# A change to a kernel

A Trainium2 kernel in raw Bass. Each change is traced through the code before it is run; then its result is given, and at the end why.

## The inputs

From the reference program:

~~~python
D_MODEL = 1024
BATCH = 1
SEQ = 1024
DEPTH = 2
DEC_BATCH = 8
DEC_SEQ = 16
PAST_LEN = 256
CHUNK = 64
META = 16
N_HEADS = 16
HEAD_DIM = 64
N_KV_A = 2
WINDOW = 128
WIN_CHUNKS = WINDOW // CHUNK
N_KV_B = 1
N_IDX_HEADS = 8
IDX_DIM = 64
TOPK_MAX = 256
Q_BLOCK = 128
D_FF = 2816
CONV_W = 3
NUM_BUCKETS = 32
MAX_DISTANCE = 128
EPS = 1e-6
N_A = (DEPTH + 1) // 2
N_B = DEPTH // 2
QKV_A = (N_HEADS + 2 * N_KV_A) * HEAD_DIM
QKV_B = (N_HEADS + 2 * N_KV_B) * HEAD_DIM
IN_B = QKV_B + N_IDX_HEADS * IDX_DIM + IDX_DIM + N_IDX_HEADS
SPLIT_B = (N_HEADS * HEAD_DIM, (N_HEADS + N_KV_B) * HEAD_DIM, QKV_B,
           QKV_B + N_IDX_HEADS * IDX_DIM, QKV_B + N_IDX_HEADS * IDX_DIM + IDX_DIM)
kernel_name = "hybrid_swa_sink_dsa_convffn_stream_step"
_drawn_inputs = setup_inputs
def setup_inputs(seed: int = 0) -> dict:
    key = jax.random.key(seed)
    ks = jax.random.split(key, 32)
    f32 = jnp.float32
    nbuf = min(WINDOW, PAST_LEN)
    def nrm(k, shape, scale=1.0):
        return jax.random.normal(k, shape, f32) * scale
    return {
        "x_prompt": nrm(ks[0], (BATCH, SEQ, D_MODEL)),
        "x_sample": nrm(ks[1], (DEC_BATCH, DEC_SEQ, D_MODEL)),
        "cache_meta_k_a": nrm(ks[2], (N_A, DEC_BATCH, META, N_KV_A, HEAD_DIM)),
        "cache_meta_v_a": nrm(ks[3], (N_A, DEC_BATCH, META, N_KV_A, HEAD_DIM)),
        "cache_win_k_a": nrm(ks[4], (N_A, DEC_BATCH, nbuf, N_KV_A, HEAD_DIM)),
        "cache_win_v_a": nrm(ks[5], (N_A, DEC_BATCH, nbuf, N_KV_A, HEAD_DIM)),
        "cache_meta_k_b": nrm(ks[6], (N_B, DEC_BATCH, META, N_KV_B, HEAD_DIM)),
        "cache_meta_v_b": nrm(ks[7], (N_B, DEC_BATCH, META, N_KV_B, HEAD_DIM)),
        "cache_k_b": nrm(ks[8], (N_B, DEC_BATCH, PAST_LEN, N_KV_B, HEAD_DIM)),
        "cache_v_b": nrm(ks[9], (N_B, DEC_BATCH, PAST_LEN, N_KV_B, HEAD_DIM)),
        "cache_kidx_b": nrm(ks[10], (N_B, DEC_BATCH, PAST_LEN, IDX_DIM)),
        "state_conv": nrm(ks[11], (DEPTH, DEC_BATCH, CONV_W - 1, D_FF)),
        "meta_tokens": nrm(ks[12], (META, D_MODEL)),
        "rpe_table": nrm(ks[13], (NUM_BUCKETS, N_HEADS), 0.5),
        "g_attn": 1.0 + nrm(ks[14], (DEPTH, D_MODEL), 0.01),
        "g_ffn": 1.0 + nrm(ks[15], (DEPTH, D_MODEL), 0.01),
        "g_final": 1.0 + nrm(ks[16], (D_MODEL,), 0.01),
        "w_qkv_a": nrm(ks[17], (N_A, D_MODEL, QKV_A), D_MODEL ** -0.5),
        "sinks_a": nrm(ks[18], (N_A, N_HEADS), 0.5),
        "w_o_a": nrm(ks[19], (N_A, N_HEADS * HEAD_DIM, D_MODEL), (N_HEADS * HEAD_DIM) ** -0.5),
        "w_in_b": nrm(ks[20], (N_B, D_MODEL, IN_B), D_MODEL ** -0.5),
        "w_o_b": nrm(ks[21], (N_B, N_HEADS * HEAD_DIM, D_MODEL), (N_HEADS * HEAD_DIM) ** -0.5),
        "w_gate": nrm(ks[22], (DEPTH, D_MODEL, D_FF), D_MODEL ** -0.5),
        "w_up": nrm(ks[23], (DEPTH, D_MODEL, D_FF), D_MODEL ** -0.5),
        "conv_w": nrm(ks[24], (DEPTH, CONV_W, D_FF), CONV_W ** -0.5),
        "conv_b": nrm(ks[25], (DEPTH, D_FF), 0.01),
        "w_down": nrm(ks[26], (DEPTH, D_FF, D_MODEL), D_FF ** -0.5),
    }
def setup_inputs(seed=0):
    import zlib
    import numpy as np
    out = dict(_drawn_inputs(seed))
    spreads = {}
    factors = {'g_attn': 2.943, 'g_ffn': 2.876, 'g_final': 5.714, 'sinks_a': 7.798, 'conv_b': 3.336}
    for name, (base, spread) in spreads.items():
        noise = np.random.default_rng([zlib.crc32(name.encode()), seed]).standard_normal(out[name].shape)
        drawn = base * np.exp(spread * noise) if base else spread * noise
        out[name] = __import__('jax').numpy.asarray(drawn.astype(out[name].dtype))
    for name, factor in factors.items():
        out[name] = (out[name] * factor).astype(out[name].dtype)
    return out
~~~

## The kernel

This version passes the check below. Parts that the changes do not touch are left out, as marked.

~~~python
from contextlib import ExitStack
import numpy as np
import concourse.bass as bass
from concourse import mybir
F32 = mybir.dt.float32
F32R = mybir.dt.float32r
I32 = mybir.dt.int32
I16 = mybir.dt.int16
U16 = mybir.dt.uint16
BF16 = mybir.dt.bfloat16
ALU = mybir.AluOpType
ACT = mybir.ActivationFunctionType
P = 128
D_MODEL = 1024
SEQ = 1024
META = 16
DEC_BATCH = 8
DEC_SEQ = 16
# ... lines 19 to 22 left out
HD = 64
# ... lines 24 to 32 left out
BIG = 1e30
KT = D_MODEL // P
FT = D_FF // P
SAMPLE = DEC_BATCH * DEC_SEQ
MAIN = META + SEQ
T = MAIN + SAMPLE + 2
NCH = 3
# ... lines 40 to 44 left out
BAND = 2 * P
FLEN = 384
SUB = DEC_BATCH * (2 + DEC_SEQ)
CW = META + BAND
# ... lines 49 to 79 left out
def build(nc, a, out):
    with ExitStack() as ctx:
        def sem(name):
            return ctx.enter_context(nc.semaphore(name))
# ... lines 84 to 104 left out
        ident = sb("ident", [P, P])
# ... lines 106 to 111 left out
        eps = sb("eps", [P, 1])
        cs = sb("conv_ctx", [P, FT, 18])
        sinkn = sb("sink_neg", [P, HEADS])
        small = sb("small", [P, 64])
# ... lines 116 to 124 left out
        R = rreg["rms_scale"]
# ... lines 126 to 145 left out
        x12 = region(
            2 * FULL,
            [("xh", [P, KT, T], F32R), ("xl", [P, KT, T], F32R)],
            [("x_in", [P, 9, D_MODEL], F32), ("m_in", [META, D_MODEL], F32)],
            [("ca", [P, HEADS // 2, 2 * CW], F32), ("vtok", [P, QT, P], F32), ("vmeta", [META, P], F32),
             ("ktok", [P, 3, P], F32), ("xa", [P, 3, 548], F32),
# ... lines 152 to 158 left out
        XH, XL = x12["xh"], x12["xl"]
        first = XL[:, :, META + 512:META + 512 + 288].bitcast(F32)
        x3 = region(
            FULL,
            [("q", [P, KT, T], F32)],
            [("crow", [20, 2, D_FF], F32), ("grow", [5, D_MODEL], F32), ("tab", [BUCKETS, HEADS], F32),
             ("bsel", [BUCKETS, FLEN], F32)],
            [("oh", [P, KT, T], F32R)],
            [("gu_hi", [P, 2, T], F32R), ("gu_lo", [P, 2, T], F32R), ("ctx_rows", [18, D_FF], F32)],
            [("rl2", [P, 1024], F32), ("rl3", [P, 1024], F32), ("kit_s", [P, DEC_BATCH, PAST], F32),
             ("ki_new", [P, 4, 2, P], F32), ("rl_s", [P, 4, 272], F32), ("skip_q", [P, 6 * T - 6208], F32),
# ... lines 170 to 173 left out
        x4 = region(
            4 * (3 * T + 1024) + 96,
            [("ga", [P, GA], F32), ("ac", [P, GA], F32), ("gb", [P, T], F32)],
            [("sq0", [P, T], F32), ("sq1", [P, T], F32), ("acc", [P, T], F32)],
            [("skip_t0", [P, T], F32), ("skip_t1", [P, T], F32), ("skip_t2", [P, T], F32), ("brow", [HEADS, FLEN], F32)],
            [("kt0", [P, T], F32), ("kt1", [P, T], F32), ("vf", [P, T], F32),
             ("kts_a", [P, 2, 160], F32), ("sbias_a", [P, 2, 160], F32), ("ri_a", [P, 2, 2, HD], F32)],
            [("skip_k", [P, 2 * T], F32), ("pta_v", [P, 2, 512], F32)],
            [("sbias_b", [P, 2, 288], F32), ("ptb_x", [P, 512], F32), ("skip_p1", [P, T - 1088], F32), ("skip_kt", [P, T], F32),
             ("xb2", [P, XBW], F32)],
            [("kit", [P, T], F32), ("kt2", [P, T], F32), ("ki_old", [P, 4, 2, P], F32),
             ("ki_spare", [P, T - 1024], F32), ("rl1", [P, 1024], F32)],
            [("skip_k0", [P, T], F32), ("kit2", [P, T], F32)],
# ... lines 187 to 193 left out
        with ExitStack() as st:
            ps = [psum(f"ps_gemm{i}", [P, NCH, 512], st) for i in range(2)]
        psum("ps_region", [P, 6 * 512])
        tb = [psum(f"ps_tr{i}", [P, 512]) for i in range(2)]
# ... lines 198 to 200 left out
        x_in = [sem(f"x_in{i}") for i in range(10)]
        dve_setup = sem("dve_setup")
        pe_tr = sem("pe_transposed")
        tr_out = [sem("tr_out_dve"), sem("tr_out_act")]
# ... lines 205 to 207 left out
        mm_done = sem("gemm_done")
        evac = [sem("gemm_out0"), sem("gemm_out1")]
        xh_done = sem("x_hi_done")
        xl_done = sem("x_lo_done")
# ... lines 212 to 217 stand in the diff
        ss_out = sem("square_mean_root_out")
        r_done = sem("rms_scale_done")
        rs_out = sem("final_roots_out")
# ... lines 221 to 233 left out
        for kind, c0, n in proj_a:
# ... lines 235 to 242 left out
        chunk_src = dict(enumerate(chunks))
        for i, (kind, c0, n) in enumerate(proj_b):
# ... lines 245 to 247 left out
        J_PA = 0
        J_WOA = J_PA + len(proj_a)
# ... lines 250 to 254 left out
        def last_job(c):
            def after_norm(base, i):
                return base + i
            if c < C_WOA:
                return after_norm(J_PA, c)
# ... lines 260 to 284 left out
        G_X = 21
# ... lines 286 to 555 left out
        def ffn_act(act, copy, l, j0):
            def tile(F, u, i, ju, jd):
# ... lines 558 to 563 left out
                copy(x3["gu_hi"][:, u, :], x4["gb"][:]).then_inc(guh_done, 1)
# ... lines 565 to 573 left out
        def ffn_dve(dve, l, j0):
# ... lines 575 to 609 left out
            def gate(F, u, j, i):
# ... lines 611 to 635 left out
            dve.memset(gb[:, T - 2:T], 0.0).then_inc(pad_ga, 1)
# ... lines 637 to 643 left out
            def take_ctx(gi0):
                for gi in (gi0, gi0 + 1):
# ... lines 646 to 648 left out
                    dve.tensor_copy(x3["ctx_rows"][:, 4 * gi * P:4 * gi * P + n], tb[g % 2][0:18, 0:n]).then_inc(tr_out[g % 2], 1)
# ... lines 650 to 723 left out
        def stream_bank(b):
            return po if b % 2 == 0 else tb[0]
# ... lines 726 to 734 left out
        def _(sp):
# ... lines 736 to 743 left out
            def load_ffn(l, c0):
                gate, up = a["w_gate"][l], a["w_up"][l]
# ... lines 746 to 748 left out
                for c, w, f in ((0, gate, 0), (1, up, 0), (2, gate, 1), (3, up, 1)):
                    one(c0 + c, w_cols(w, f * P, P), c0 + c - 1)
                with sp.Fori(0, FT // 2 - 1) as i:
                    f = 2 * i + 2
                    srcs = [gate[:, bass.ds(f * P, P)], None, None, up[:, bass.ds(f * P, P)],
                            gate[:, bass.ds(f * P + P, P)], up[:, bass.ds(f * P + P, P)]]
                    for k, src in enumerate(srcs):
# ... lines 756 to 763 left out
            def store_ctx(l, g0):
                sp.wait_ge(tr_out[0], (g0 + 7) // 2)
                sp.wait_ge(tr_out[1], (g0 + 6) // 2)
                rows = x3["ctx_rows"]
                sp.dma_start(out[11][l, 0], rows[0:2, :]).then_inc(ctx_out, 16)
                sp.dma_start(out[17][l].rearrange("b w f -> (b w) f"), rows[2:18, :]).then_inc(ctx_out, 16)
            sp.dma_start(ident[:], a["c_ident"]).then_inc(ident_in, 16)
# ... lines 771 to 780 stand in the diff
                sp.dma_start(x3["crow"][0:16, l, :], a["state_conv"][l].rearrange("b w f -> (b w) f")).then_inc(const_in, 16)
                sp.dma_start(x3["crow"][16:19, l, :], a["conv_w"][l]).then_inc(const_in, 16)
                sp.dma_start(x3["crow"][19:20, l, :], a["conv_b"][l:l + 1]).then_inc(const_in, 16)
# ... lines 784 to 799 left out
            sp.wait_ge(tr_out[1], 12)
            sp.dma_start(bias_dram.rearrange("h p f -> h p f"), x4["brow"][:].unsqueeze(1).to_broadcast([HEADS, P, FLEN])).then_inc(bias_out, 16)
            j = J_PA
# ... lines 803 to 827 left out
            sp.wait_ge(tr_out[0], (G_KV_A + 3) // 2 + (G_KV_A + 3) % 2)
            sp.wait_ge(tr_out[1], (G_KV_A + 4) // 2)
# ... lines 830 to 882 left out
            sp.wait_ge(mm_done, J_PB)
            sp.dma_start(x3["to_stream"][:], a["c_to_stream"]).then_inc(tos_in, 16)
            def load_ki(b):
# ... lines 886 to 892 stand in the diff
                load_w(c)
            sp.wait_ge(evac[J_PB % 2], J_PB // 2 + 1)
            sp.dma_start(x4["kit2"][64:128, :], x4["kit"][0:64, :]).then_inc(ki_dup, 16)
            for par in range(2):
                g = G_KI + par
                sp.wait_ge(tr_out[g % 2], g // 2 + 1)
# ... lines 899 to 923 left out
            for g in range(G_KV_B + 1, G_KV_B + 3):
                sp.wait_ge(tr_out[g % 2], g // 2 + 1)
            kvtok = hreg["kvtok"]
            for kv, (ip, im, isam) in enumerate(((6, 9, 14), (7, 10, 15))):
# ... lines 928 to 963 left out
            for c in range(C_WOB + 3, C_FFB):
                if c == C_WOB + 5:
                    sp.wait_ge(p_mul, 2 * NU)
                    for m in range(KT):
                        sp.dma_start(h[:, m, :], park_dram[:, m * T:(m + 1) * T]).then_inc(back[m], 16)
# ... lines 969 to 972 left out
            sp.dma_start(x12["gfin"][:], bass.AP(tensor=gf.tensor, offset=0, ap=[[0, P], [1, D_MODEL]])).then_inc(gf_in, 16)
            store_ctx(1, G_CTX_B)
            for tt in range(9):
                g = G_FIN + 9 + tt
                sp.wait_ge(tr_out[g % 2], g // 2 + 1)
                sp.wait_ge(fin_scaled, tt + 1)
                dst = out[0][0, P * tt:P * (tt + 1), :] if tt < 8 else out[1].rearrange("b t d -> (b t) d")
                sp.dma_start(dst, x12["yt"][:, tt, :]).then_inc(stores, 16)
# ... lines 981 to 983 left out
        def _(pool):
# ... lines 985 to 990 left out
                pool.tensor_tensor(wlo[c % 3][:, :, 0:n], raw[c % 2][:, :, 0:n],
                                   whi[c % 3][:, :, 0:n].bitcast(F32), ALU.subtract).then_inc(w_split, 1)
            def add_squares(m):
# ... lines 994 to 1002 stand in the diff
                    split(c)
                    if c in (c0 - 4, c0 - 2, c0):
                        add_one(m, c - c0 + 5)
# ... lines 1006 to 1021 left out
            def split_output(layer, i):
# ... lines 1023 to 1033 left out
                pool.tensor_tensor(dst(XL), o, dst(OH).bitcast(F32), ALU.subtract).then_inc(p_out, 1)
# ... lines 1035 to 1053 left out
            def add_stream_masks(i):
# ... lines 1055 to 1057 left out
                if b >= 0:
                    pool.wait_ge(mask_in, 16 * 8 * (b + 1))
                    pool.wait_ge(p_red, RED[1][STREAM_AT[b - 1]]["end"])
                    pool.tensor_tensor(rreg["comb_s"][:, :, 0:272], x4["sbias_b"][:, :, 0:272],
                                       hreg["mask_s"][:].unsqueeze(1).to_broadcast([P, 2, 272]), ALU.add).then_inc(p_comb, 1)
                else:
                    pool.tensor_copy(rreg["comb_s"][:, :, 256:272], x4["sbias_b"][:, :, 256:272]).then_inc(p_comb, 1)
            def add_masks(i):
# ... lines 1066 to 1077 left out
                if t == 0:
                    pool.tensor_copy(comb[:, BAND:BAND + 2 * META].rearrange("p (a n) -> p a n", a=2), two[:, :, P - META:P])
                    dst = comb[:, P:P + 320].rearrange("p (a n) -> p a n", a=2)[:, :, 0:P]
                    bias, mask = two[:, :, P:BAND], mask_b(0)[:, META:META + P]
                else:
                    dst = bass.AP(tensor=comb.tensor, offset=comb.offset, ap=[list(comb.ap[0]), [BAND + 2 * META, 2], [1, BAND]])
                    bias, mask = two, mask_b(t)[:, META + far_keys(t):META + far_keys(t) + BAND]
                pool.tensor_tensor(dst, bias, mask.unsqueeze(1).to_broadcast([P, 2, mask.shape[1]]), ALU.add).then_inc(p_comb, 1)
# ... lines 1086 to 1102 left out
            def scale_rows(i):
                j = J_PB + i
                pool.wait_ge(evac[j % 2], j // 2 + 1)
                dst = x4["kt2"][:] if i == 5 else q[:, i - 6, :]
# ... lines 1107 to 1113 stand in the diff
                pool.memset(m01[:], 0.0).then_inc(masks, 1)
                for c in range(6):
                    pool.memset(hreg["scm"][:, sc_off[c + 2]:sc_off[c + 2] + META], 0.0).then_inc(masks, 1)
# ... lines 1117 to 1121 left out
            for i, (kind, c0, n) in enumerate(proj_b):
# ... lines 1123 to 1125 left out
                if i == 4:
                    pool.wait_ge(tos_in, 16)
                    pool.wait_ge(wi_in, 16 * IDX_HEADS)
                    pool.tensor_tensor(x3["to_stream"][:], x3["to_stream"][:],
                                       x3["wi_rows"][:].unsqueeze(2).to_broadcast([P, DEC_BATCH, P]), ALU.mult).then_inc(tos_scaled, 1)
# ... lines 1131 to 1163 left out
        def _(pe):
            def tr_free(g):
                if g >= 2:
                    pe.wait_ge(tr_out[g % 2], g // 2)
            def gemm(c, j, x_hi, x_lo, n=P, gate=None, between=None, l=0, frees_low=False):
                pe.wait_ge(w_split, c + 1)
                if j >= 2:
                    pe.wait_ge(evac[j % 2], j // 2)
                wh, wl = whi[c % 3], wlo[c % 3]
                x0, ch = X0[l], CHL[l]
                if gate is not None:
                    for k in range(KT):
                        pe.wait_ge(xh_done, gate + k + 1)
                        for w in (wh, wl):
                            for m in range(NCH):
                                pe.matmul(ps[j % 2][0:n, m, 0:ch], w[:, k, 0:n], x_hi[:, k, x0 + m * ch:x0 + (m + 1) * ch],
                                          start=(k == 0 and w is wh), stop=False)
                    for k in range(KT):
                        pe.wait_ge(xl_done, low_count(gate // KT, k))
                        for m in range(NCH):
                            mm = pe.matmul(ps[j % 2][0:n, m, 0:ch], wh[:, k, 0:n], x_lo[:, k, x0 + m * ch:x0 + (m + 1) * ch],
                                           start=False, stop=(k == KT - 1))
                    mm.then_inc(mm_done, 1)
                    return
                for k in range(KT):
                    for w, x in ((wh, x_hi), (wh, x_lo), (wl, x_hi)):
                        for m in range(NCH):
                            mm = pe.matmul(ps[j % 2][0:n, m, 0:ch], w[:, k, 0:n], x[:, k, x0 + m * ch:x0 + (m + 1) * ch],
                                           start=(k == 0 and w is wh and x is x_hi), stop=(k == KT - 1 and w is wl))
                        if between is not None and x is x_lo:
                            between(k)
                        if frees_low and x is x_lo:
# ... lines 1196 to 1207 stand in the diff
                guh, gul = x3["gu_hi"], x3["gu_lo"]
                x0, ch = X0[m // 2], CHL[m // 2]
                gemm(c0, j0, XH, XL, gate=8 * m, l=m // 2)
                square_sum(m, G_END_A if m == 1 else G_END_B)
                for k in range(1, 4):
                    gemm(c0 + k, j0 + k, XH, XL, l=m // 2)
                def job(c, j, i, n_it):
# ... lines 1215 to 1219 left out
                    for k in range(KT):
                        for w, x in ((wh, XH), (wh, XL), (wl, XH)):
                            for m_ in range(NCH):
                                mm = pe.matmul(ps[j % 2][:, m_, 0:ch], w[:, k, :], x[:, k, x0 + m_ * ch:x0 + (m_ + 1) * ch],
                                               start=(k == 0 and w is wh and x is XH), stop=(k == KT - 1 and w is wl))
                    mm.then_inc(mm_done, 1)
                def down(c, j, i, f_done):
# ... lines 1227 to 1230 left out
                    for m_ in range(KT):
                        pe.wait_ge(evac[(j + m_) % 2], (j + m_) // 2 + 6 * i)
                        pe.nop(nofuse=True)
                        for u in range(2):
                            wh, wl = whi[(c + u) % 3], wlo[(c + u) % 3]
                            for w, x in ((wh, guh), (wh, gul), (wl, guh)):
                                for i_ in range(NCH):
# ... lines 1238 to 1291 left out
            def prompt(layer, lead, scores, keys, values, meta_values):
# ... lines 1293 to 1313 left out
                def products(g):
# ... lines 1315 to 1323 left out
                    bank, slot = out_bank(layer, i), pt_slot(layer, g["v"])
# ... lines 1325 to 1345 left out
                    if not layer and u["b"] is not None and u["b"] >= 0:
# ... lines 1347 to 1349 left out
                        for h in range(KV_A):
                            c = slice(HD * h, HD * (h + 1))
                            pe.matmul(bank[HD * r:HD * (r + 1), c], x12["sa_v"][:, s2, c], slot[:, HD * h:HD * (h + 1)],
                                      start=True, stop=False)
                            mm = pe.matmul(bank[HD * r:HD * (r + 1), c], x12["sa_vc"][:, s2, c],
# ... lines 1355 to 1375 left out
            for k in range(KT):
                mm = pe.transpose(tb[0][:, k * 5:(k + 1) * 5], x3["grow"][:, k * P:(k + 1) * P], ident[0:5, 0:5])
            mm.then_inc(pe_tr, 1)
            for g in range(1, G_X):
                tt, kk = divmod(g - 1, 2)
                if kk == 0:
                    pe.wait_ge(x_in[tt], 16)
                tr_free(g)
                for i in range(4):
                    k = 4 * kk + i
                    if tt < 9:
                        mm = pe.transpose(tb[g % 2][:, i * P:(i + 1) * P], x12["x_in"][:, tt, k * P:(k + 1) * P], ident[:])
                    else:
                        mm = pe.transpose(tb[g % 2][:, i * META:(i + 1) * META], x12["m_in"][:, k * P:(k + 1) * P], ident[0:META, 0:META])
                mm.then_inc(pe_tr, 1)
            def constants():
                pe.wait_ge(const_in, 16 * N_CONST)
                for l in range(2):
                    g = G_X + l
                    tr_free(g)
                    for f in range(FT):
                        mm = pe.transpose(tb[g % 2][:, f * 20:(f + 1) * 20], x3["crow"][:, l, f * P:(f + 1) * P], ident[0:20, 0:20])
                    mm.then_inc(pe_tr, 1)
# ... lines 1399 to 1412 stand in the diff
            pe.wait_ge(evac[j % 2], j // 2 + 1)
            for gi in range(2):
                g = G_KV_A + gi
                tr_free(g)
                for i in range(4):
                    mm = pe.transpose(tb[g % 2][:, i * P:(i + 1) * P], x4["vf"][:, cols(4 * gi + i)], ident[:])
# ... lines 1419 to 1421 left out
            pe.transpose(tb[g % 2][:, 0:P], x4["vf"][:, 0:P], ident[:])
            pe.transpose(tb[g % 2][:, P:2 * P], x4["vf"][:, MAIN:MAIN + SAMPLE], ident[:]).then_inc(pe_tr, 1)
            g = G_KV_A + 3
            tr_free(g)
            for i, c in enumerate((cols(QT - 1), slice(MAIN, MAIN + SAMPLE), slice(0, P))):
                for kv in range(KV_A):
                    mm = pe.transpose(tb[g % 2][:, i * P + kv * HD:i * P + (kv + 1) * HD], kt_a(kv)[64:128, c], ident[64:128, 64:128])
            mm.then_inc(pe_tr, 1)
            def keys_a(g):
# ... lines 1431 to 1434 left out
                for kv in range(KV_A):
                    d = slice(HD * kv, HD * (kv + 1))
                    for src, rows, c in ((x12["sa_k"], P, 0), (x12["sa_kc"], 32, P)):
                        for p in range(2):
                            mm = pe.matmul(tb[j % 2][HD * p:HD * (p + 1), 160 * kv + c:160 * kv + c + rows],
                                           src[0:rows, b % 2, d], ident[0:rows, 0:rows], start=True, stop=True)
# ... lines 1441 to 1474 left out
            pe.wait_ge(tr_out[0], (G_END_A + 1) // 2)
            pe.wait_ge(tr_out[1], G_END_A // 2)
# ... lines 1477 to 1483 left out
            for m_ in range(KT):
                gemm(C_WOA + m_, J_WOA + m_, OH, XL, frees_low=m_ == KT - 1)
            ffn(C_FFA, J_FFA, 1, 0, G_CTX_A)
# ... lines 1487 to 1493 stand in the diff
                tr_free(g)
                for i, tt in enumerate((range(0, 5), range(5, 9))[par]):
                    c = cols(tt) if tt < 8 else slice(MAIN, MAIN + SAMPLE)
                    mm = pe.transpose(tb[g % 2][:, 72 * i:72 * (i + 1)], x4["kit"][0:72, c], ident[0:72, 0:72])
                mm.then_inc(pe_tr, 1)
            def cached(b):
# ... lines 1500 to 1502 left out
                for i in range(2):
                    mm = pe.transpose(tb[g % 2][:, P * i:P * (i + 1)], ki_cached(b)[:, i, :], ident[:])
                mm.then_inc(pe_tr, 1)
            gemm(C_PB + 2, J_PB + 2, XH, XL, between=cached)
# ... lines 1507 to 1515 left out
            def mixed(j):
                m0, m1 = ((0, MIX), (MIX, MIXED))[j - J_MIX]
                def some(k):
                    if k == 0:
                        pe.wait_ge(evac[(j - 1) % 2], (j - 1) // 2 + 1)
                        if j == J_MIX:
                            pe.wait_ge(ki_dup, 16)
                            for g in (G_KIS + DEC_BATCH - 2, G_KIS + DEC_BATCH - 1):
                                pe.wait_ge(tr_out[g % 2], g // 2 + 1)
                    for m in range(m0 + k * (m1 - m0) // KT, m0 + (k + 1) * (m1 - m0) // KT):
                        index_chunk(m)
                gemm(C_PB + j - J_PB, j, XH, XL, between=some)
# ... lines 1528 to 1534 left out
            def stream_products(b):
                if b >= 2:
                    pe.wait_ge(ix_srelu, b - 1)
                bank = stream_bank(b)
# ... lines 1539 to 1564 left out
            for gi in range(3):
# ... lines 1566 to 1569 left out
                if gi:
                    pe.wait_ge(tr_out[(g - 1) % 2], (g - 1) // 2 + 1)
                for i in range(4 if gi < 2 else 2):
                    tt = 4 * gi + i
# ... lines 1574 to 1648 left out
            pe.wait_ge(tr_out[0], (G_END_B + 1) // 2)
            pe.wait_ge(tr_out[1], G_END_B // 2)
# ... lines 1651 to 1659 left out
            for m_ in range(KT):
                gemm(C_WOB + m_, J_WOB + m_, OH, XL, l=1, frees_low=m_ == KT - 1)
# ... lines 1662 to 1664 left out
            def turn_final(gi):
                g = G_FIN + gi
                kk, tt = divmod(gi, 9)
                c = cols(tt) if tt < 8 else slice(MAIN, MAIN + SAMPLE)
                tr_free(g)
                for i in range(4):
                    mm = pe.transpose(tb[g % 2][:, P * i:P * (i + 1)], h[:, 4 * kk + i, c], ident[:])
# ... lines 1672 to 1679 stand in the diff
                mm = pe.matmul(far[0][:, tt:tt + 1], x4["sq0"][:, c], mean_w[:, 0:1], start=False, stop=True)
            mm.then_inc(mm_done, 1)
            for gi in range(3, 18):
                turn_final(gi)
        def take_rows(eng, copy, g):
            eng.wait_ge(pe_tr, g + 1)
            bank = tb[g % 2]
            if g == 0:
                src, dst = bank[:, 0:40].rearrange("p (k n) -> p k n", k=KT), gT[:]
            elif g < G_X:
                tt, kk = divmod(g - 1, 2)
                if tt < 9:
                    c = cols(tt) if tt < 8 else slice(MAIN, MAIN + SAMPLE)
                    src, dst = bank[:, :].rearrange("p (k n) -> p k n", k=4), h[:, 4 * kk:4 * kk + 4, c]
                else:
                    src = bank[:, 0:4 * META].rearrange("p (k n) -> p k n", k=4)
                    dst = h[:, 4 * kk:4 * kk + 4, 0:META]
            elif g < G_X + 2:
                src, dst = bank[:, 0:20 * FT].rearrange("p (f n) -> p f n", f=FT), convT[:, g - G_X]
            else:
                src, dst = bank[0:HEADS, 0:FLEN], x4["brow"][:]
            copy(dst, src).then_inc(tr_out[g % 2], 1)
        def take_pair_probs(eng, copy, layer, g):
            j, bank, w = g["j"], tb[g["j"] % 2], g["w"]
            eng.wait_ge(p_tr, j + 1)
            if g["keys"] is not None:
# ... lines 1706 to 1709 left out
                copy(dst, bank[:, 0:w]).then_inc(p_ev[j % 2], 1)
# ... lines 1711 to 1717 left out
            copy(pt_slot(layer, v)[:, 0:w], bank[:, 0:w]).then_inc(p_ev[j % 2], 1)
        def take_kv_a(eng, copy, g):
            eng.wait_ge(pe_tr, g + 1)
            i = g - G_KV_A
            bank = tb[g % 2]
            if i < 2:
                ins = copy(x12["vtok"][:, 4 * i:4 * i + 4, :], bank[:, :].rearrange("p (k n) -> p k n", k=4))
            elif i == 2:
                copy(x12["vmeta"][:], bank[0:META, 0:P])
                ins = copy(rreg["vsam"][:], bank[:, P:2 * P])
            else:
                copy(x12["ktok"][:, 0:2, :], bank[:, 0:2 * P].rearrange("p (k n) -> p k n", k=2))
                ins = copy(x12["ktok"][0:META, 2, :], bank[0:META, 2 * P:3 * P])
            ins.then_inc(tr_out[g % 2], 1)
        @block.scalar
        def _(act):
            def copy(dst, src, scale=1.0):
                return act.activation(dst, src, ACT.Copy, scale=scale)
            def norm(m, j_prev):
                if m == 1:
# ... lines 1738 to 1758 stand in the diff
                    for g in gs:
                        if g["who"] == "act":
                            take_pair_probs(act, copy, layer, g)
                def probs(i, r):
# ... lines 1763 to 1767 left out
                    act.activation(x, x, ACT.Exp, bias=stat(0, i, r), scale=-1.0, accum_out=stat(1, i, r)).then_inc(p_exp, 1)
                def repeat_inverse(i):
# ... lines 1770 to 1772 left out
                    copy(inverse(layer, i), stat(2, i).unsqueeze(2).to_broadcast([P, 2, HD])).then_inc(p_wide, 1)
                for n in range(NU + LAG):
# ... lines 1775 to 1778 left out
                    part(parts[1])
                    if WIDE < n <= NU:
                        repeat_inverse(n - 1)
# ... lines 1782 to 1793 stand in the diff
            for g in range(G_KV_A, G_END_A):
                if g % 2:
                    take_kv_a(act, copy, g)
            prompt(0)
            norm(1, J_FFA)
            ffn_act(act, copy, 0, J_FFA)
            norm(2, J_PB)
            act.wait_ge(parked, 16)
            def take_cached(b):
                g = G_KIS + b
                act.wait_ge(pe_tr, g + 1)
                copy(x3["kit_s"][:, b, :], tb[g % 2][:, 0:PAST]).then_inc(tr_out[g % 2], 1)
# ... lines 1806 to 1824 left out
            def counts(view, cand_at, n_before):
                act.wait_ge(cand_new, cand_at)
                for k, c in enumerate(ACT_COLS):
# ... lines 1828 to 1831 left out
                    act.activation(out_, x, ACT.Sign, bias=candm[:, c:c + 1], scale=-1.0,
                                   accum_out=cnt[:, c:c + 1]).then_inc(act_cnt, 1)
            def take_projection(i):
                j = J_PB + i
                act.wait_ge(mm_done, j + 1)
                if i == 5:
                    copy(c3(x4["kt2"][:]), pse(j)).then_inc(evac[j % 2], 1)
                else:
                    copy(c3(q[:, i - 6, :]), pse(j), -HD ** -0.5).then_inc(evac[j % 2], 1)
            def take_kv_b(g):
# ... lines 1842 to 1844 left out
                copy(hreg["kvtok"][:, k:k + m, :], tb[1][:, 0:P * m].rearrange("p (k n) -> p k n", k=m)).then_inc(tr_out[g % 2], 1)
# ... lines 1846 to 1850 left out
            for n, (kind, j, view) in enumerate(steps):
# ... lines 1852 to 1856 left out
            prompt(1)
            norm(3, J_FFB)
            ffn_act(act, copy, 1, J_FFB)
# ... lines 1860 to 1866 stand in the diff
                y = x12["yt"][:, tt, 0:512]
                copy(y, y, rs_f[:, tt:tt + 1]).then_inc(fin_scaled, 1)
        @block.vector
        def _(dve):
            def copy(dst, src):
                return dve.tensor_copy(dst, src)
            def low_part(m, k):
                dve.wait_ge(xh_done, 8 * m + k + 1)
                g = gT[:, k, NORM_G[m]:NORM_G[m] + 1]
# ... lines 1876 to 1892 stand in the diff
                        if m == 3:
                            dve.wait_ge(back[k], 16)
                        residual(dve, (m - 1) // 2, j0 + k, k)
                    if k:
                        if m == 2:
                            low_part(m, k - 1)
                        if k < KT - 1 or m not in (1, 3):
                            add_square(m, k - 1)
# ... lines 1901 to 1904 left out
                if m in (1, 3):
                    add_square(m, KT - 2)
                    dve.wait_ge(xl_read, KT * (m // 2 + 1))
                    low_part(m, KT - 1)
                    add_square(m, KT - 1)
                if m < 4:
                    scale(m)
            def prompt(layer, reduce_far, reduce_near, between):
# ... lines 1913 to 1921 left out
                def part(gs):
                    for g in gs:
                        if g["who"] == "dve":
                            take_pair_probs(dve, copy, layer, g)
                        if finished(layer, g) is not None:
                            finish(finished(layer, g))
                for n in range(NU + LAG):
# ... lines 1929 to 1937 left out
                    if 1 <= n <= NU:
# ... lines 1939 to 1941 left out
                        dve.reciprocal(stat(2, n - 1), stat(1, n - 1)).then_inc(p_rinv, 1)
# ... lines 1943 to 1948 left out
                    between(n)
                for v in range(V_END[layer] - 2, V_END[layer]):
                    if BY_V[v]["last"]:
                        finish(BY_V[v]["u"])
# ... lines 1953 to 1965 stand in the diff
            for i, (kind, c0, _) in enumerate(proj_a):
                j = J_PA + i
                dve.wait_ge(mm_done, j + 1)
                src = pse(j)
                if kind == "k":
                    dve.tensor_tensor(c3(x4["kt0"][0:64, :]), src[0:64], c3(R[0:64, :]), ALU.mult)
                    ins = dve.tensor_tensor(c3(x4["kt1"][64:128, :]), src[64:128], c3(R[64:128, :]), ALU.mult)
                elif kind == "v":
                    ins = dve.tensor_tensor(c3(x4["vf"][:]), src, c3(R[:]), ALU.mult)
                else:
                    ins = dve.scalar_tensor_tensor(c3(q[:, c0 // P, :]), src, -HD ** -0.5, c3(R[:]), ALU.mult, ALU.mult)
                ins.then_inc(evac[j % 2], 1)
# ... lines 1978 to 1981 left out
            for g in range(G_KV_A, G_END_A):
                if g % 2 == 0:
                    take_kv_a(dve, copy, g)
# ... lines 1985 to 1987 left out
            dve.memset(OH[:, :, T - 2:T].bitcast(F32), 0.0).then_inc(pad_done, 1)
# ... lines 1989 to 2002 left out
            def reduce_a(i, r):
# ... lines 2004 to 2008 left out
                if u["b"] is not None:
                    bias = x4["sbias_a"][:, r, :] if u["b"] >= 0 else x4["sbias_a"][:, r, 128:144]
                    sink = srow[:, r, 2:3]
                else:
                    bias = ca[:, u["pr"], CW * r:CW * (r + 1)] if u["t"] else first[:, u["pr"], 144 * r:144 * (r + 1)]
                    sink = sinkn[:, 2 * u["pr"] + r:2 * u["pr"] + r + 1]
                dve.tensor_tensor_reduce(x_of(0, i)[:, a:b], far[r][:, o:o + w], bias, 1.0, sink, ALU.add, ALU.min,
                                         stat(0, i, r)).then_inc(p_red, 1)
            prompt(0, lambda i, r: None, reduce_a, mask_window)
# ... lines 2018 to 2024 stand in the diff
            dve.wait_ge(ctx_out, 32)
            def take_qi(i):
                j = J_PB + 1 + i
# ... lines 2028 to 2031 left out
                o = MAIN - 2 * CH
                dve.tensor_tensor(x3["qis"][:, :, i, :], src[:, 2, o:o + SAMPLE].rearrange("p (b t) -> p b t", b=DEC_BATCH),
                                  R[:, MAIN:MAIN + SAMPLE].rearrange("p (b t) -> p b t", b=DEC_BATCH), ALU.mult)
                dve.tensor_tensor(c3(dst[:]), pse(j), c3(R[:]), ALU.mult).then_inc(evac[j % 2], 1)
            take_qi(0)
            kitok = hreg["kitok"]
            for par in range(2):
# ... lines 2039 to 2041 left out
                src = tb[g % 2][:, 0:72 * n].rearrange("p (k c) -> p k c", k=n)
                dve.tensor_copy(kitok[:, 5 * par:5 * par + n, 0:HD], src[:, :, 0:HD])
                dve.tensor_scalar(kitok[:, 5 * par:5 * par + n, HD:], src[:, :, HD:], wi_scale, None, ALU.mult).then_inc(tr_out[g % 2], 1)
# ... lines 2045 to 2057 left out
            for g in (G_KI, G_KI + 1):
                dve.wait_ge(tr_out[g % 2], g // 2 + 1)
            for i, (n0, n1) in enumerate(((0, half // 2), (half // 2, 3 * half // 2))):
# ... lines 2061 to 2069 left out
            def F(o, n=7):
                return small[:, o:o + n]
# ... lines 2072 to 2075 left out
            def done(ins):
                ins.then_inc(srch, 1)
# ... lines 2078 to 2085 left out
            def counts(view, n_before, i=None, per=0):
                for k, c in enumerate(DVE_COLS):
# ... lines 2088 to 2090 left out
                    dve.tensor_scalar(unread[k % 2][:, 0:x.shape[1]], x, candm[:, c:c + 1], None, ALU.is_lt, ALU.add,
                                      accum_out=cnt[:, c:c + 1]).then_inc(cnt_done, 1)
                wait_at(dve, act_cnt, 3 * n_before + 3, 3 * per, i)
                wait_at(dve, cnt_done, 4 * n_before + 4, 4 * per, i)
            for c in range(6):
                ins = dve.memset(inadm[c], -BIG)
# ... lines 2097 to 2109 left out
            def flip(fill):
                for c in range(7):
                    x = search_cols(c)
                    ins = dve.tensor_scalar(x, x, sign[:, c:c + 1], None, ALU.mult)
                done(ins)
                for c in range(6):
                    ins = dve.memset(inadm[c], fill)
                done(ins)
            def bits(view, kind, top, rounds, unroll):
                for k in range(unroll + 1):
                    ins = dve.memset(bv[:, k:k + 1], 2.0 ** (top - k))
# ... lines 2121 to 2140 left out
            for c in range(7):
                ins = dve.scalar_tensor_tensor(low_kept(c), high_half(c), high[:, c:c + 1], low_half(c), ALU.is_equal, ALU.mult)
# ... lines 2143 to 2157 left out
            def mask_step(c, k, made):
# ... lines 2159 to 2167 left out
                elif k == 2:
                    dve.tensor_scalar(B, x, t1, None, ALU.is_gt, ALU.add, accum_out=cnt[:, c:c + 1]).then_inc(srch, 1)
# ... lines 2170 to 2181 left out
            def reduce_far_b(i, r):
                t = UNITS[i]["t"]
                F = far_keys(t)
# ... lines 2185 to 2193 left out
            def reduce_near_b(i, r):
# ... lines 2195 to 2199 left out
                if t is None:
                    bias = rreg["comb_s"][:, r, 0:w] if w > META else rreg["comb_s"][:, r, 256:272]
                    dve.tensor_tensor_reduce(x[:, w * r:w * (r + 1)], far[r][:, o:o + w], bias, 1.0, BIG, ALU.add, ALU.min,
# ... lines 2203 to 2220 left out
            def mask_between(n):
                if n == 2:
                    dve.memset(OH[:, :, T - 2:T].bitcast(F32), 0.0).then_inc(pad_done, 1)
# ... lines 2224 to 2230 left out
            for gi in range(18):
                g = G_FIN + gi
                kk, tt = divmod(gi, 9)
# ... lines 2234 to 2240 stand in the diff
                    dve.tensor_tensor(y, tb[g % 2][:], gain, ALU.mult).then_inc(tr_out[g % 2], 1)
                else:
                    dve.scalar_tensor_tensor(y, tb[g % 2][:], rs_f[:, tt:tt + 1], gain, ALU.mult, ALU.mult).then_inc(tr_out[g % 2], 1)
OUT_SHAPES = [
    (1, SEQ, D_MODEL), (DEC_BATCH, DEC_SEQ, D_MODEL),
# ... lines 2246 to 2252 left out
def kernel(**inputs):
# ... lines 2254 to 2263 left out
    out = [nc.dram_tensor(f"out_{i}", shape, F32, kind="ExternalOutput").ap() for i, shape in enumerate(OUT_SHAPES)]
# ... lines 2265 to 2267 left out
~~~

## The check

Each version is built for the chip and then run in the instruction-level simulator with its race detector on. The run must end, and the outputs must be finite and agree with the reference within bounds. A version can fail by a data race, a semaphore race, a deadlock, NaN or inf, wrong values, a read of memory that it has not written, or a refusal by the build. The simulator fills memory that was never written with NaN and refuses most reads of bytes that still belong to an earlier tile. The race detector takes semaphore waits and drains, with what follows from them, as order. Queue order serves between TensorE's matmuls and transposes, except in the row-tile case below; on another engine it does not order a compute instruction's write after an earlier compute instruction's read, whatever the distance. It also counts as data races, when nothing orders them, two engines on one PSUM bank and 32-partition quadrant, reads included; two matmuls from different row tiles of one tiling mode into one bank and quadrant; and two Pool instructions in which different Q7 cores both read or both write the same 16 partitions, the cores being counted from each operand's start partition. A wait on an engine's compute instruction covers its earlier compute instructions. Most reads of SBUF or PSUM bytes last written under another tensor's name are refused, padding included.

## Change 1, to the kernel above

~~~diff
--- before.py
+++ after.py
@@ -212,6 +212,13 @@
         xl_read = sem("o_lo_read_by_last_job")
         def low_count(m, k):
             return KT * m + k + 1
+        x_squared = sem("x_squares_summed")
+        x_root = sem("x_roots_done")
+        x_inv = sem("x_inverse_roots_done")
+        x_spread = sem("x_inverse_roots_spread")
+        x_scale = sem("x_scale_out")
+        x_r = small[:, 44:54]
+        X_TILES = ((0, 1, 2, 3), (4, 5, 6, 7), (8, 9))
         sq_done = sem("square_done")
         acc_done = sem("squares_added")
         ss_done = sem("square_mean_done")
@@ -771,10 +778,10 @@
             sp.dma_start(x3["grow"][0:2], a["g_attn"]).then_inc(gains_in, 16)
             sp.dma_start(x3["grow"][2:4], a["g_ffn"]).then_inc(gains_in, 16)
             sp.dma_start(x3["grow"][4:5], a["g_final"].rearrange("(a d) -> a d", a=1)).then_inc(gains_in, 16)
+            sp.dma_start(x12["m_in"][:], a["meta_tokens"]).then_inc(x_in[9], 16)
             for tt in range(QT):
                 sp.dma_start(x12["x_in"][:, tt, :], a["x_prompt"][0, P * tt:P * (tt + 1), :]).then_inc(x_in[tt], 16)
             sp.dma_start(x12["x_in"][:, 8, :], a["x_sample"].rearrange("b t d -> (b t) d")).then_inc(x_in[8], 16)
-            sp.dma_start(x12["m_in"][:], a["meta_tokens"]).then_inc(x_in[9], 16)
             for c in range(2):
                 load_w(c)
             for l in range(2):
@@ -886,7 +893,7 @@
                 src = a["cache_kidx_b"][0, b].rearrange("(a p) d -> p a d", p=P)
                 for p in range(2):
                     sp.dma_start(ki_cached(b)[:, :, HD * p:HD * (p + 1)], src).then_inc(ki_in[b], 16)
-            sp.wait_ge(ss_done, 9)
+            sp.wait_ge(ss_done, 6)
             for b in range(DEC_BATCH):
                 load_ki(b)
             for c in range(C_PB + 3, C_PB + 5):
@@ -994,9 +1001,9 @@
                 for k in range(1, KT, 2):
                     add_one(m, k)
             def add_one(m, k):
-                pool.wait_ge(sq_done, 8 * m + k + 1)
+                pool.wait_ge(sq_done, 8 * (m - 1) + k + 1)
                 if k > 1:
-                    pool.wait_ge(acc_done, 7 * m + k - 1)
+                    pool.wait_ge(acc_done, 7 * (m - 1) + k - 1)
                 pool.tensor_tensor(x4["acc"][:], x4["acc"][:], x4["sq0"][:], ALU.add).then_inc(acc_done, 1)
             def split_ffn(c0, m):
                 for c in range(c0 - 5, c0 + 4):
@@ -1107,7 +1114,7 @@
                 pool.tensor_tensor(dst, dst, R[:], ALU.mult).then_inc(p_scaled, 1)
             def set_masks_b():
                 pool.wait_ge(parked, 16)
-                pool.wait_ge(sq_done, 24)
+                pool.wait_ge(sq_done, 16)
                 pool.wait_ge(xl_done, low_count(2, KT - 1))
                 pool.wait_ge(ix_sum, DEC_BATCH)
                 m01 = hreg["m01"]
@@ -1196,12 +1203,12 @@
                             mm.then_inc(xl_read, 1)
                 mm.then_inc(mm_done, 1)
             def square_sum(m, g):
-                pe.wait_ge(acc_done, 7 * (m + 1))
+                pe.wait_ge(acc_done, 7 * m)
                 pe.wait_ge(tr_out[0], (g + 1) // 2)
                 pe.wait_ge(tr_out[1], g // 2)
                 for i in range(NCH):
                     if i == 2:
-                        pe.wait_ge(ss_out, 3 * m + 1)
+                        pe.wait_ge(ss_out, 3 * m - 2)
                     pe.matmul(tb[i % 2][:, 0:CH], mean_w[:], x4["acc"][:, i * CH:(i + 1) * CH],
                               start=True, stop=True).then_inc(ss_done, 1)
             def ffn(c0, j0, m, gu0, g_ctx):
@@ -1399,14 +1406,25 @@
                 g = G_X + 2
                 tr_free(g)
                 pe.matmul(tb[g % 2][0:HEADS, 0:FLEN], x3["tab"][:], x3["bsel"][:], start=True, stop=True).then_inc(pe_tr, 1)
-            def squares_between(k):
-                if k == 6:
-                    square_sum(0, G_X)
+            def spread_x_scale():
+                pe.wait_ge(x_inv, 1)
+                pe.wait_ge(tr_out[0], (G_X + 1) // 2)
+                pe.wait_ge(tr_out[1], G_X // 2)
+                for n, tiles in enumerate(X_TILES):
+                    if n == 2:
+                        pe.wait_ge(x_scale, 1)
+                    for i, tt in enumerate(tiles):
+                        w = META if tt == 9 else P
+                        mm = pe.matmul(tb[n % 2][:, P * i:P * i + w], x_r[0:w, tt:tt + 1].to_broadcast([w, P]), ident[0:w, 0:w],
+                                       start=True, stop=True)
+                    mm.then_inc(x_spread, 1)
             pe.wait_ge(dve_setup, 1)
             for i, (kind, _, n) in enumerate(proj_a):
-                gemm(i, J_PA + i, XH, XL, n, gate=0 if i == 0 else None, between=squares_between if i == 1 else None)
+                gemm(i, J_PA + i, XH, XL, n, gate=0 if i == 0 else None)
+                if i == 0:
+                    spread_x_scale()
                 if i == 1:
-                    pe.wait_ge(ss_out, 3)
+                    pe.wait_ge(x_scale, 3)
                     constants()
             pe.wait_ge(kdup, 32)
             j = J_PA + 1
@@ -1487,7 +1505,7 @@
             gemm(C_PB, J_PB, XH, XL, HD + IDX_HEADS, gate=16)
             square_sum(2, G_KI)
             gemm(C_PB + 1, J_PB + 1, XH, XL)
-            pe.wait_ge(ss_out, 9)
+            pe.wait_ge(ss_out, 6)
             pe.wait_ge(evac[J_PB % 2], J_PB // 2 + 1)
             for par in range(2):
                 g = G_KI + par
@@ -1672,8 +1690,8 @@
                 mm.then_inc(pe_tr, 1)
             for gi in range(3):
                 turn_final(gi)
-            pe.wait_ge(acc_done, 7 * 4 + 6)
-            pe.wait_ge(sq_done, 8 * 5)
+            pe.wait_ge(acc_done, 7 * 3 + 6)
+            pe.wait_ge(sq_done, 8 * 4)
             for tt in range(9):
                 c = cols(tt) if tt < 8 else slice(MAIN, MAIN + SAMPLE)
                 pe.matmul(far[0][:, tt:tt + 1], x4["acc"][:, c], mean_w[:, 0:1], start=True, stop=False)
@@ -1738,21 +1756,20 @@
                     act.wait_ge(stores, 16 * 22)
                 def high_part(k):
                     copy(XH[:, k, :], h[:, k, :], gT[:, k, NORM_G[m]:NORM_G[m] + 1]).then_inc(xh_done, 1)
-                if m == 0:
-                    for k in range(KT):
-                        high_part(k)
                 for k in range(KT):
                     if m:
                         j = j_prev - KT + k
                         act.wait_ge(evac[j % 2], j // 2 + 1)
-                    if 0 < m < 4:
+                    if m < 4:
                         high_part(k)
+                    if m == 0:
+                        continue
                     dst = x4["acc"] if k == 0 else x4["sq0"] if k % 2 else x4["sq1"]
                     if k >= 3:
-                        act.wait_ge(acc_done, 7 * m + k - 2)
+                        act.wait_ge(acc_done, 7 * (m - 1) + k - 2)
                     act.activation(dst[:], h[:, k, :], ACT.Square).then_inc(sq_done, 1)
-                for i in range(NCH if m < 4 else 0):
-                    act.wait_ge(ss_done, 3 * m + i + 1)
+                for i in range(NCH if 0 < m < 4 else 0):
+                    act.wait_ge(ss_done, 3 * (m - 1) + i + 1)
                     act.activation(R[:, i * CH:(i + 1) * CH], tb[i % 2][:, 0:CH], ACT.Sqrt, bias=eps[:, 0:1]).then_inc(ss_out, 1)
             def prompt(layer):
                 def part(gs):
@@ -1782,12 +1799,34 @@
                     if n < NU:
                         probs(n, 1)
                     part(parts[2])
-            for g in range(1, G_X, 2):
-                take_rows(act, copy, g)
+            act.wait_ge(dve_setup, 4)
+            act.activation(small[:, 54:55], eps[:, 0:1], ACT.Sqrt, bias=eps[:, 0:1])
+            for n, tt in enumerate((9, 0, 1, 2, 3, 4, 5, 6, 7, 8)):
+                w = META if tt == 9 else P
+                x = x12["m_in"][:] if tt == 9 else x12["x_in"][:, tt, :]
+                act.wait_ge(x_in[tt], 16)
+                if n >= 2:
+                    act.wait_ge(x_squared, n - 1)
+                act.activation(x4["sq1" if n % 2 else "sq0"][0:w, 0:D_MODEL], x, ACT.Square,
+                               accum_out=x_r[0:w, tt:tt + 1]).then_inc(x_squared, 1)
+                if tt == 8:
+                    take_rows(act, copy, 18)
+            act.wait_ge(x_squared, 10)
+            act.activation(x_r, x_r, ACT.Sqrt, bias=eps[:, 0:1], scale=1.0 / D_MODEL).then_inc(x_root, 1)
             act.wait_ge(tr_out[0], (G_X + 1) // 2)
             act.wait_ge(tr_out[1], G_X // 2)
             act.wait_ge(dve_setup, 3)
             norm(0, 0)
+            for n, tiles in enumerate(X_TILES):
+                act.wait_ge(x_spread, n + 1)
+                bank = tb[n % 2]
+                if n < 2:
+                    c0 = META + 4 * P * n
+                    ins = copy(R[:, c0:c0 + 4 * P], bank[:])
+                else:
+                    copy(R[:, MAIN:MAIN + SAMPLE], bank[:, 0:P])
+                    ins = copy(R[:, 0:META], bank[:, P:P + META])
+                ins.then_inc(x_scale, 1)
             for g in range(G_X, G_LOAD):
                 take_rows(act, copy, g)
             act.wait_ge(mm_done, J_WOA)
@@ -1860,7 +1899,7 @@
             norm(4, J_FIN)
             act.wait_ge(mm_done, J_FIN + 1)
             act.activation(rs_f[:], far[0][:, 0:9], ACT.Sqrt, bias=eps[:, 0:1]).then_inc(rs_out, 1)
-            act.wait_ge(r_done, 13)
+            act.wait_ge(r_done, 10)
             for tt in range(9):
                 g = G_FIN + tt
                 act.wait_ge(tr_out[g % 2], g // 2 + 1)
@@ -1876,17 +1915,17 @@
                 dve.scalar_tensor_tensor(XL[:, k, :], h[:, k, :], g, XH[:, k, :].bitcast(F32),
                                          ALU.mult, ALU.subtract).then_inc(xl_done, 1)
             def add_square(m, k):
-                if k and (k % 2 == 0 or m == 0 or (m in (1, 3) and k == KT - 1)):
-                    dve.wait_ge(sq_done, 8 * m + k + 1)
+                if k and (k % 2 == 0 or (m in (1, 3) and k == KT - 1)):
+                    dve.wait_ge(sq_done, 8 * (m - 1) + k + 1)
                     if k > 1:
-                        dve.wait_ge(acc_done, 7 * m + k - 1)
+                        dve.wait_ge(acc_done, 7 * (m - 1) + k - 1)
                     dve.tensor_tensor(x4["acc"][:], x4["acc"][:], x4["sq1" if k % 2 == 0 else "sq0"][:], ALU.add).then_inc(acc_done, 1)
             def scale(m):
                 for i in range(NCH):
-                    dve.wait_ge(ss_out, 3 * m + i + 1)
+                    dve.wait_ge(ss_out, 3 * (m - 1) + i + 1)
                     r = R[:, i * CH:(i + 1) * CH]
                     dve.reciprocal(r, r).then_inc(r_done, 1)
-                dve.wait_ge(r_done, 3 * (m + 1))
+                dve.wait_ge(r_done, 3 * m)
             def add_and_norm(m, j0):
                 for k in range(KT + 1):
                     if k < KT:
@@ -1953,13 +1992,17 @@
             dve.memset(mean_w[:], 1.0 / D_MODEL).then_inc(dve_setup, 1)
             dve.memset(h[:, :, T - 2:T], 0.0).then_inc(dve_setup, 1)
             dve.memset(eps[:], EPS).then_inc(dve_setup, 1)
-            for g in range(0, G_X, 2):
-                take_rows(dve, copy, g)
+            dve.memset(x_r, 1.0).then_inc(dve_setup, 1)
+            for g in range(G_X):
+                if g != 18:
+                    take_rows(dve, copy, g)
             for k in range(KT):
                 low_part(0, k)
-            for k in range(KT):
-                add_square(0, k)
-            scale(0)
+                if k == 1:
+                    dve.wait_ge(x_root, 1)
+                    dve.reciprocal(x_r, x_r).then_inc(x_inv, 1)
+            dve.memset(R[:, T - 2:T], 1.0)
+            dve.wait_ge(x_scale, 3)
             dve.wait_ge(const_in, 16 * N_CONST)
             dve.tensor_tensor(sinkn[:], row15, sinkn[:], ALU.subtract).then_inc(s_srow, 1)
             dve.tensor_tensor(srow[:, :, 2], srow[:, :, 1], srow[:, :, 0], ALU.subtract).then_inc(s_srow, 1)
@@ -2018,7 +2061,7 @@
             add_and_norm(1, J_WOA)
             ffn_dve(dve, 0, J_FFA)
             add_and_norm(2, J_PB - KT)
-            dve.wait_ge(sq_done, 24)
+            dve.wait_ge(sq_done, 16)
             dve.wait_ge(mm_done, J_PB + 1)
             dve.tensor_tensor(c3(x4["kit"][0:72, :]), pse(J_PB)[0:72], c3(R[0:72, :]), ALU.mult).then_inc(evac[J_PB % 2], 1)
             dve.wait_ge(parked, 16)
@@ -2234,7 +2277,7 @@
                 if gi == 3:
                     dve.wait_ge(rs_out, 1)
                     dve.reciprocal(rs_f[:], rs_f[:]).then_inc(r_done, 1)
-                    dve.wait_ge(r_done, 13)
+                    dve.wait_ge(r_done, 10)
                 dve.wait_ge(pe_tr, g + 1)
                 y, gain = x12["yt"][:, tt, 512 * kk:512 * (kk + 1)], x12["gfin"][:, 512 * kk:512 * (kk + 1)]
                 if kk == 0:
~~~

### Trace

1. The diff, hunk by hunk.
 - New semaphores `x_squared`, `x_root`, `x_inv`, `x_spread`, `x_scale`; `x_r = small[:, 44:54]`; `X_TILES`.
 - SP loads `m_in` before the `x_in` tiles.
 - `ss_done` 9 becomes 6; Pool's `add_one` and `set_masks_b` use counts less one norm.
 - `square_sum` counts shift. `squares_between` goes, and `spread_x_scale` uses `tb[0]`, `tb[1]`, `x_r`, `ident`.
 - PE waits: `ss_out` 9 to 6, `acc_done` 34 to 27, `sq_done` 40 to 32.
 - ACT: norm 0 no longer squares `h`; ten `Square` instructions read `x_in`/`m_in`, write `sq0`/`sq1`, and accumulate into `x_r`. ACT takes row group 18 and copies the spread scale to `R`.
 - DVE: fourth setup memset, all row groups but 18, `x_r` reciprocal, `R` padding memset, no `scale(0)`; final `r_done` 13 to 10.

2. Shifted counts. Norms 1 to 3 run `sq_done` to 8, 16, 24 and norm 4 to 32; `acc_done` is 7 per norm, then 6 of the last, so 27. In `square_sum(1)`, `ss_out` is awaited at 3·1−2 = 1; for m = 2, at 4, after norm 1's three. ACT awaits `ss_done` at 3(m−1)+i+1: 1, 2, 3, then 4 to 6, then 7 to 9. `r_done` is 9 after norm 3 and 10 after the `rs_f` reciprocal. The printed waits at 6, 16 and 10 agree. Left-out lines cannot be checked.

3. Could the split of row groups confuse `tr_out[0]`, now raised by DVE and ACT? Group 18 uses `tb[0]`. PE issues it after `tr_free(18)`, `tr_out[0] >= 9`, which is groups 0 to 16. ACT reads after `pe_tr >= 19` and raises the count to 10. PE's group 20 waits for 10, and DVE takes 20 only after `pe_tr >= 21`. So increments on `tr_out[0]` are strictly ordered. On `tr_out[1]`, DVE makes 1 to 19, ten in all; group 21 waits for 10 before ACT takes it. `divmod(17, 2)` gives tile 8, half 1, so ACT's part of `h` is disjoint from DVE's.

4. The squares. For n = 0 ACT writes `sq0[0:16, 0:1024]`, column 9 of `x_r`; n = 1 `sq1`, column 0; n = 2 `sq0` again after `x_squared >= 1`; n = 9 `sq1` after `x_squared >= 8`, covering n = 7. Is `x_r` fully written? DVE's `memset(x_r, 1.0)` raises `dve_setup` to 4, and ACT waits for 4. This initialises rows 16 to 127 of column 9. `eps` is third, so the dummy `Sqrt` into `small[:, 54:55]` has its input. After `x_squared >= 10` the root is sqrt(sum/1024 + EPS). The padding rows stay finite.

5. `xh` shares a region with `x_in` and `m_in`. Can an XH write pass a square's read? A queue does not order that, but ACT waits on `x_squared >= 10` before `norm(0)`. PE's transposes are finished by `tr_out[0] >= 11` and `tr_out[1] >= 10`. DVE's XL writes wait on `xh_done`, which descends from those. Norm 0 with `if m == 0: continue` raises `xh_done` eight times, as job 0 needs.

6. The reciprocal. DVE runs `low_part(0, 0)`, `low_part(0, 1)`, waits `x_root >= 1`, inverts in place and raises `x_inv`. PE waits for it after gemm 0, which needs all eight `xl_done`; these follow on DVE without another foreign wait except `xh_done`. ACT has signalled `x_root` before norm 0. There is no cycle here.

7. The spread. `lhsT` is `x_r[0:w, tt:tt+1]` broadcast to [w, 128], `rhs` the w×w identity; out[p, j] = x_r[j]. Four tiles fill 512 columns, one bank. Each `start=True` clears flags over the bank, but nothing accumulates. For n = 2, columns 0:128 and 128:144 of `tb[0]` are written after `x_scale >= 1`. Does K = 16 beside K = 128 make two row tiles? Both operands start at partition 0, so there are not two row positions of one mode.

8. ACT copies 16:528, 528:1040, then 1040:1168 and 0:16, matching META, prompt and sample order. `x_spread` is awaited at 1, 2, 3. PE does not touch the banks in gemm 1 and awaits `x_scale >= 3` before `constants()`. PE's jobs 0 and 1 need no `evac`, so DVE waiting for `x_scale >= 3` blocks nobody. `sq0`, `sq1` bytes become `kt0`, `kt1` only after that wait, hence after the squares.

9. Columns 1168:1170 of `R` come from `dve.memset(R[:, T - 2:T], 1.0)`, with no increment. The projection evacuations read `c3(R[:])`, all 1170 columns. Removing `scale(0)` also removed DVE's wait on its own `r_done`. Does another chain cover the memset? `x_scale` descends from `x_inv`, which precedes the memset; `mm_done >= 1` descends from `xl_done`, earlier too. So only queue order stands between. Two DVE instructions lie between, on `sinkn` and `srow`, besides three waits. The Trainium skill says a same-engine Vector read-after-write needs a semaphore, yet that one intervening Vector operation removed the stale read when measured. The check's stated refusal, whatever the distance, names a write after a read, which this is not. The exposure stays partly open.

10. Other `R` orders: ACT's copies and DVE's padding columns are disjoint; DVE reads ACT's columns after `x_scale >= 3`. The later in-place norms still have `scale`'s waits. `m_in` moving ahead keeps its own semaphore `x_in[9]`, and PE and ACT both wait for it.

11. Ranking: counts, banks, row ownership and values agree. The one risk is a data race on the two padding columns of `R`; two intervening DVE instructions and the wait on `x_scale` separate write from read, which speaks for order but without a semaphore from the memset. The forecast is a pass, with B as the main alternative.

Verdict before the run: it passes the check (chance of passing: 60 in 100).

### Result

The version failed with a data race.

~~~text
RaceCondition: Single-core race (core 0)
READ(rms_scale) without proper synchronization with prior op WRITE(rms_scale) which is DVE instruction #34, but this READ is only synchronized with DVE instructions through #33.
Prior Instruction I-16082 : DVE Memset out=[dt.float32@rms_scale_set+1168:[[1170, 128], [1, 2]]] mode=Const constant=1065353216 
Current Instruction I-16088 : DVE TensorTensor wait:S[gemm_done]>=1 out=[dt.float32@kt0_set:[[1170, 64], [1, 1170]]] in=[dt.float32@ps_gemm0_set:[[1536, 64], [512, 3], [1, 390]], dt.float32@rms_scale_set:[[1170, 64], [1, 1170]]] op=AluOpType.mult 
~~~

## Trying a fix

Step 9 found this. DVE #34, I-16082, is its padding memset, columns 1168 and 1169 of `rms_scale`; I-16088 is the `kt0` multiply. Coverage ends at #33, the reciprocal behind `x_inv`. Putting the memset ahead of that reciprocal brings it under the existing `x_scale` wait.

~~~diff
--- before.py
+++ after.py
@@ -2000,7 +2000,7 @@
                 low_part(0, k)
                 if k == 1:
+                    dve.memset(R[:, T - 2:T], 1.0)
                     dve.wait_ge(x_root, 1)
                     dve.reciprocal(x_r, x_r).then_inc(x_inv, 1)
-            dve.memset(R[:, T - 2:T], 1.0)
             dve.wait_ge(x_scale, 3)
             dve.wait_ge(const_in, 16 * N_CONST)
~~~

The wait for `x_scale` at 3 follows ACT's copies, PE's spread and `x_inv`, so it covers the reciprocal and the memset now before it. No count changes, and the memset waits for nothing new. ACT's copies into `R` end at column 1168, so the two writers stay disjoint. The remaining risk is a later fault that this race hid, such as a count shifted by the removed norm in a left-out line. A pass is more likely. Chance of passing: 83 in 100.

The patched version passed the check.

The run confirms that this order satisfies the check; the patched version was not run on a chip. The try misplaces #33. Counted from 1, the printed lines give DVE four memsets, twenty row groups and `low_part(0, 0)` and `low_part(0, 1)`, so the reciprocal is #27. `low_part(0, 7)` is then #33, reached through `gemm_done`, and the memset is #34, as the message says. The patch cures the fault: both `x_inv` and the later `xl_done` increments now cover the memset. It gives up no part of the change and adds no wait.

## Why change 1 failed

The rule is the check's: waits, drains and what follows from them make order. Queue order serves between TensorE's matmuls and transposes, except in the row-tile case, and the run shows that it did not serve for this Vector write and read.

Before change 1, `scale(0)` wrote the padding columns too and ended with a wait on `r_done`.

The Trainium skill's Vector page reports stale reads gone after one intervening Vector operation. Two stood here, so likely only the checker objects; that was not run on a chip.

The trace in hindsight. Step 9 found the exact pair and showed correctly that neither `x_scale` nor `mm_done` covers the memset. It then went wrong by letting the two instructions on `sinkn` and `srow` stand in for order. The Trainium skill's measurement of one intervening operation concerns the chip, while the check grants queue order between TensorE's matmuls and transposes. The sentence about a write after an earlier read was taken as leaving a read after a write open, which was assumed without support.

Step 11 also contradicted step 9: it counted the wait on `x_scale` as speaking for order, although that wait descends from the reciprocal issued before the memset.

What would have decided it is printed: the memset carries no `then_inc`, and the last increment before it that `gemm_done` depends on is the `xl_done` of `low_part(0, 7)`. The patched version leaves the memset without an increment of its own and places it ahead of instructions whose increments the reader does wait for.

To carry over. When a change replaces a full-buffer write that ended in a wait with a partial Vector write, make sure that a wait before the later Vector reader depends, directly or through other engines, on an increment carried by that write or by a later Vector compute instruction, or that a drain orders the two; operations in between did not count with this checker.
